# Two-layer attention and convolution transformer with a top-two expert mixture

A Trainium2 kernel in raw Bass, and a series of changes to it. Each change is traced through the code, then its result is given.

Two layers run attention, a gated convolution branch and an output projection, with a dense feed-forward block in the first layer; a router then sends tokens to eight experts in three rounds of 96 slots each. `sp` streams weights into a five-slot `ring`, `pe` does the matmuls and transposes into eight PSUM banks, `act` evaluates functions and copies banks to scratch, and `dve` does the elementwise work and the sums into `fT`. All engines run at once, and only counting semaphores order them across engines. In the expert loops `at(v, per)` turns a count per expert into a running total over all rounds. Five semaphores start above zero through `dve.sem_inc`, so that waits for earlier work pass in the first expert.

## The inputs

The reference program's inputs, by name, type and shape:

~~~text
x: float32 [1, 256, 1024]
c: float32 [1, 1024]
ctx: float32 [1, 256, 1024]
c_ctx: float32 [1024]
w_ada: float32 [2, 1024, 6144]
b_ada: float32 [2, 6144]
norm1_g: float32 [2, 1024]
w_in: float32 [2, 1024, 1792]
q_norm_g: float32 [2, 64]
k_norm_g: float32 [2, 64]
dw_w: float32 [2, 31, 512]
dw_b: float32 [2, 512]
conv_ln_g: float32 [2, 512]
conv_ln_b: float32 [2, 512]
w_out: float32 [2, 1024, 1024]
norm2_g: float32 [2, 1024]
ffn_w1: float32 [1, 1024, 2816]
ffn_w3: float32 [1, 1024, 2816]
ffn_w2: float32 [1, 2816, 1024]
router_w: float32 [1, 1024, 8]
router_b: float32 [1, 8]
exp_w1: float32 [1, 8, 1024, 2816]
exp_w3: float32 [1, 8, 1024, 2816]
exp_w2: float32 [1, 8, 2816, 1024]
final_g: float32 [1024]
~~~

## The kernel

This version passes the check below. Parts that the changes do not touch are left out, as marked.

~~~python
from contextlib import ExitStack
import concourse.bass as bass
from concourse import mybir
ALU = mybir.AluOpType
ACT = mybir.ActivationFunctionType
F32 = mybir.dt.float32
AX = mybir.AxisListType.X
P = 128
D = 1024
KT = D // P
S = 256
TT = 2 * S
HD = 64
NQ = 512
NC = 4
INW = 1792
TAPS = 31
PAD = TAPS // 2
FF = 2816
NF = FF // P
NE = 8
EPS = 1e-6
C = 96
ROUNDS = -(-S // C)
BIG = 1000.0
SLOTS = 5
SLOT = 2 * 3 * D
OFF = [s * SLOT for s in range(SLOTS)]
TAIL = OFF[4] + SLOT
RING = TAIL + 3 * D
MOE0 = 41
CONSTS = ["ident", "mean_d", "mean_head", "mean_conv", "rot", "halves", "before", "ones"]
COS = len(CONSTS) * P
SIN = COS + S
IOTA = SIN + S
REV = IOTA + 3 * C
NCONST = REV + NE
def tiles_in(k):
    return 3 if (MOE0 + k) % SLOTS == 4 else 2
FIRST = [sum(tiles_in(i) for i in range(k)) for k in range(11)]
assert FIRST[10] == NF
def backbone(nc, t, out):
    with ExitStack() as ctx:
        def sb(name, cols, rows=P):
            return ctx.enter_context(nc.sbuf_tensor(name, [rows, cols], F32))
        def sem(name):
            return ctx.enter_context(nc.semaphore(name))
# ... lines 48 to 69 left out
        bank = [ctx.enter_context(nc.psum_tensor(f"bank{i}", [P, 512], F32)) for i in range(8)]
# ... lines 71 to 73 left out
        def const(name):
            i = CONSTS.index(name) * P
            return con[:, i:i + P]
# ... lines 77 to 112 left out
        L = [{n: sem(f"{n}_{l}") for n in names} for l in range(2)]
# ... lines 114 to 130 left out
        def k_major(w, a, b):
            return w.rearrange("(k p) n -> p k n", p=P)[:, :, a:b]
        def slot(n, k, w, at=0):
            a = OFF[n % SLOTS] + at
            return ring[:, a:a + k * w].rearrange("p (k n) -> p k n", k=k)
        fills = []
        def fill(parts, free):
            n = len(fills)
            fills.append(([(slot(n, k, w, at), src) for k, w, at, src in parts], free))
            return n
        F = [{}, {}]
        for l in range(2):
            m = L[l]
            def ada(n):
                fill([(KT, 768, 0, k_major(t["w_ada"][l], 768 * n, 768 * (n + 1)))], (m["mod_mm"], n + 1))
# ... lines 146 to 170 left out
        def arrived(eng, n):
            eng.wait_ge(filled[n % SLOTS], landed[n])
        def units(l):
            u = [(c, hh, qt, 0, 0) for c in range(NC) for hh in range(2) for qt in range(2)]
            if l == 0:
                u += [(c, hh, qt, 2, 1) for c in range(NC) for hh in range(2) for qt in range(2)]
            return u
# ... lines 178 to 180 left out
        def _(sp):
# ... lines 182 to 199 left out
            def expert_fill(k, e):
                s = (MOE0 + k) % SLOTS
                w = tiles_in(k) * P
                a, f = OFF[s], FIRST[k] * P
                for i, name in enumerate(["exp_w1", "exp_w3"]):
                    src = t[name][0, e].rearrange("(k p) n -> p k n", p=P)[:, :, f:f + w]
                    dst = ring[:, a + i * KT * w:a + (i + 1) * KT * w].rearrange("p (k n) -> p k n", k=KT)
                    sp.dma_start(dst, src).then_inc(filled[s], 16)
                src = t["exp_w2"][0, e][f:f + w, :].rearrange("(k p) n -> p k n", p=P)
                dst = ring[:, a + 2 * KT * w:a + 3 * KT * w].rearrange("p (k n) -> p k n", n=D)
                sp.dma_start(dst, src).then_inc(filled[s], 16)
            for r in range(ROUNDS):
                base = NE * r
                for k in range(SLOTS):
                    if r == 0:
                        n = MOE0 + k - SLOTS
                        sp.wait_ge(*fills[n][1])
                        if (MOE0 + k) % SLOTS == 4:
                            sp.wait_ge(L[1]["mix_ready"], NC)
                    else:
                        sp.wait_ge(w2_mm, NF * (base - 1) + FIRST[k + SLOTS + 1])
                    expert_fill(k, 0)
                with sp.Fori(0, NE - 1) as e:
                    for k in range(SLOTS, 2 * SLOTS):
                        sp.wait_ge(w2_mm, NF * e + (NF * base + FIRST[k - SLOTS + 1]))
                        expert_fill(k, e)
                    for k in range(SLOTS):
                        sp.wait_ge(w2_mm, NF * e + (NF * base + FIRST[k + SLOTS + 1]))
                        expert_fill(k, e + 1)
                for k in range(SLOTS, 2 * SLOTS):
                    sp.wait_ge(w2_mm, NF * (base + NE - 1) + FIRST[k - SLOTS + 1])
                    expert_fill(k, NE - 1)
            for n in range(2):
# ... lines 233 to 236 left out
        def _(pe):
# ... lines 238 to 251 left out
            def modulate(l, part):
                m = L[l]
                if l == 0 and part == 0:
                    pe.wait_ge(silu_ready, 1)
                for n in part:
                    arrived(pe, F[l]["ada"][n])
                    w = slot(F[l]["ada"][n], KT, 768)
                    for j in range(6):
                        col = 2 * (6 * n + j)
                        for k in range(KT):
                            i = mm(bank[6][:, col:col + 2], w[:, k, j * P:(j + 1) * P], silu_cv[:, k, :],
                                   start=(k == 0), stop=(k == KT - 1))
                    i.then_inc(m["mod_mm"], 1)
            def norm_stats(sq, st, T):
                for k in range(KT):
                    pe.wait_ge(sq, k + 1)
                    i = mm(bank[4][:, 0:T], const("mean_d"), hv[:, k, 0:T], start=(k == 0), stop=(k == KT - 1))
                i.then_inc(st, 1)
            for l in range(2):
                m = L[l]
                ns = len(segs[l])
                TQ = ns * S
                if l == 0:
                    pe.wait_ge(silu_ready, 2)
                modulate(l, range(3))
                if l == 1:
                    pe.wait_ge(x2, 2 * KT)
                norm_stats(m["sq1"], m["st1"], TT)
                pe.wait_ge(m["h1_ready"], 2 * KT)
                arrived(pe, F[l]["qkv"])
                w = slot(F[l]["qkv"], KT, 768)
                for i_ in range(7):
                    if i_ < 5:
                        j = i_
                        T = TQ if j < 4 else TT
                        if j >= 2:
                            pe.wait_ge(m["qk_sq"], j - 1)
                            pe.wait_ge(m["qk_raw"], j - 1)
                        for k in range(KT):
                            i = mm(bank[j % 2][:, 0:T], w[:, k, j * P:(j + 1) * P], hv[:, k, 0:T],
                                   start=(k == 0), stop=(k == KT - 1))
                        i.then_inc(m["qk_mm"], 1)
                    j = i_ - 1
                    if 0 <= j < 5:
                        T = TQ if j < 4 else TT
                        pe.wait_ge(m["qk_sq"], j + 1)
                        if j >= 2:
                            pe.wait_ge(m["qk_rstd"], j - 1)
                        mm(bank[2 + j % 2][:, 0:T], const("mean_head"), tmpA[j % 2][:, 0:T],
                           start=True, stop=True).then_inc(m["qk_stat"], 1)
                    j = i_ - 2
                    if 0 <= j < 5:
                        pe.wait_ge(m["qk_norm"], j + 1)
                        if j >= 2:
                            pe.wait_ge(m["roped"], j - 1)
# ... lines 307 to 312 left out
                i.then_inc(m["v_mm"], 1)
                for c in range(NC):
                    arrived(pe, F[l]["u"][c // 2])
                    w = slot(F[l]["u"][c // 2], 2 * KT, 256)
                    if c == 0:
                        pe.wait_ge(m["qk_raw"], 5)
                        pe.wait_ge(m["qk_sq"], 5)
                        pe.wait_ge(m["qk_rstd"], 5)
                    if c >= 2:
                        pe.wait_ge(m["glu"], c - 1)
                    for half in range(2):
                        for k in range(KT):
                            i = mm(bank[2 * half + c % 2][:, 0:TQ],
# ... lines 326 to 331 left out
                U = units(l)
                pe.wait_ge(m["glu"], NC)
                pe.wait_ge(m["ks_ready"], 1)
                pe.wait_ge(m["v_ready"], 1)
                for st in range(len(U) + 2):
# ... lines 337 to 357 left out
                    if 0 <= u < len(U):
# ... lines 359 to 369 left out
                        i.then_inc(m["pv_mm"], 1)
                pe.wait_ge(m["conv_step"], NC * TAPS)
                for c in range(NC):
                    i = mm(bank[7][:, 0:TQ], const("mean_conv"), acc[c][:, 0:TQ], start=(c == 0), stop=(c == 3))
                i.then_inc(m["mean_mm"], 1)
                pe.wait_ge(m["mod_ready"], 2)
                for c in range(NC):
                    pe.wait_ge(m["ln_sq"], c + 1)
                    i = mm(bank[6][:, 0:TQ], const("mean_conv"), (tmpA + tmpB)[c][:, 0:TQ],
                           start=(c == 0), stop=(c == 3))
                i.then_inc(m["var_mm"], 1)
                pe.wait_ge(m["exp_done"], len(U))
                pe.wait_ge(m["pt_ready"], len(U))
                pe.wait_ge(m["o_ready"], len(U) // 4)
                pe.wait_ge(m["mix_ready"], NC)
                for j in range(KT):
                    arrived(pe, F[l]["wo"][j // 4])
# ... lines 387 to 396 left out
                if l == 0:
                    for n in range(NF):
                        arrived(pe, F[0]["w13"][n // 2])
                        w = slot(F[0]["w13"][n // 2], 2 * KT, 256)
                        if n >= 2:
                            pe.wait_ge(a_ready, n - 1)
                        for half in range(2):
                            for k in range(KT):
                                i = mm(bank[2 * half + n % 2][:, :], w[:, half * KT + k, (n % 2) * P:(n % 2 + 1) * P],
                                       hv[:, k, :], start=(k == 0), stop=(k == KT - 1))
                        i.then_inc(f_mm, 1)
                    pe.wait_ge(a_ready, NF)
                    for d in range(KT):
                        arrived(pe, F[0]["w2"][d // 2])
                        w = slot(F[0]["w2"][d // 2], NF, 256)
                        if d >= 2:
                            pe.wait_ge(x2, 2 * (d - 1))
                        for n in range(NF):
                            i = mm(bank[4 + d % 2][:, :], w[:, n, (d % 2) * P:(d % 2 + 1) * P], aT[n],
                                   start=(n == 0), stop=(n == NF - 1))
                        i.then_inc(y_mm, 1)
            for b in range(4):
# ... lines 419 to 425 left out
            for n in range(2):
                for k in range(KT):
                    i = mm(bank[4][:, n * NE:(n + 1) * NE], hv[:, k, n * P:(n + 1) * P],
                           rw[:, k * NE:(k + 1) * NE], start=(k == 0), stop=(k == KT - 1))
            i.then_inc(lg_mm, 1)
            pe.wait_ge(mask_ready, 1)
            mask = [small[:, 0:NE], small[:, NE:2 * NE]]
            mm(bank[5][:, 0:NE], const("before"), mask[0], start=True, stop=True)
            mm(bank[5][:, NE:2 * NE], const("before"), mask[1], start=True, stop=False)
            mm(bank[5][:, NE:2 * NE], const("ones"), mask[0], start=False, stop=True).then_inc(pos_mm, 1)
            pe.wait_ge(tok_ready, 4)
            pe.wait_ge(pos_ready, 1)
            def expert(e, base):
                def at(v, per):
                    return per * e + (per * base + v)
                pe.wait_ge(sel_ready, at(1, 1))
                pe.wait_ge(ytok_ready, at(1, 2))
                for half in range(2):
                    for c in range(4):
                        for n in range(2):
                            k = half * 4 + c
                            i = mm(bank[4 + half][:, c * C:(c + 1) * C], h2tok[:, n, k * P:(k + 1) * P],
                                   sel[:, n, :], start=(n == 0), stop=(n == 1))
                    i.then_inc(g_mm, 1)
                def second(n, k, j):
                    s = (MOE0 + k) % SLOTS
                    w = tiles_in(k)
                    a = OFF[s] + 2 * KT * w * P + j * D
                    pe.wait_ge(ea_ready, at(n + 3, NF))
                    if n == 0:
                        pe.wait_ge(yT_ready, at(1, 2))
                    for d in range(KT):
                        i = mm(bank[2 + d // 4][:, (d % 4) * C:(d % 4 + 1) * C], ring[:, a + d * P:a + (d + 1) * P],
                               ae[n % 2], start=(n == 0 and d % 4 == 0), stop=(n == NF - 1),
                               skip_group_check=True)
                    i.then_inc(w2_mm, 1)
                pe.wait_ge(xg_ready, at(2, 2))
                prev = None
                for k in range(2 * SLOTS):
                    s = (MOE0 + k) % SLOTS
                    w = tiles_in(k) * P
                    a = OFF[s]
                    pe.wait_ge(filled[s], at(level[s] + 48 * (k // SLOTS + 1), 96))
                    for j in range(tiles_in(k)):
                        n = FIRST[k] + j
                        pe.wait_ge(ea_ready, at(n + 1, NF))
                        for half in range(2):
                            for q in range(KT):
                                col = a + (half * KT + q) * w + j * P
                                i = mm(bank[n % 2][:, half * C:(half + 1) * C], ring[:, col:col + P], xg[:, q, :],
                                       start=(q == 0), stop=(q == KT - 1))
                        i.then_inc(eh_mm, 1)
                        if prev is not None:
                            second(*prev)
                        prev = (n, k, j)
                        if n == 6:
                            pe.wait_ge(acc_done, at(1, 4))
                            for q in range(2):
                                i = pe.transpose(bank[6][0:C, q * P:(q + 1) * P], selg[:, q, :], ident)
                            i.then_inc(st_mm, 1)
                second(*prev)
                for half in range(2):
                    pe.wait_ge(yT_ready, at(half + 2, 2))
                    for c in range(4):
                        i = pe.transpose(bank[4 + half][0:C, c * P:(c + 1) * P], yT[:, half * 4 + c, :], ident)
                    i.then_inc(yt_mm, 1)
                pe.wait_ge(sgt_ready, at(1, 1))
                for pr in range(4):
                    pe.wait_ge(ytok_ready, at(pr // 2 + 2, 2))
                    if pr >= 2:
                        pe.wait_ge(acc_done, at(pr, 4))
                    for c in range(2):
                        k = 2 * pr + c
                        i = mm(bank[6 + pr % 2][:, c * S:(c + 1) * S], ytok[:, k * P:(k + 1) * P], sgT,
                               start=True, stop=True)
                    i.then_inc(sc_e, 1)
            for r in range(ROUNDS):
                with pe.Fori(0, NE) as e:
                    expert(e, NE * r)
            for k in range(KT):
                pe.wait_ge(sqf, k + 1)
                i = mm(bank[4][:, 0:S], const("mean_d"), hv[:, k, 0:S], start=(k == 0), stop=(k == KT - 1))
            i.then_inc(stf, 1)
# ... lines 509 to 515 left out
        def _(act):
# ... lines 517 to 526 left out
            act.dma_start(rb[:, :], t["router_b"][0:1, :].partition_broadcast(P)
                          if False else t["router_b"][0:1, :].to_broadcast([P, NE])).then_inc(vec_in, 16)
            f = act.activation
            def root(dst, bank_, T, stat, n, done):
                act.wait_ge(stat, n)
                f(dst[:, 0:T], bank_[:, 0:T], ACT.Sqrt, bias=eps[:, 0:1]).then_inc(done, 1)
# ... lines 533 to 539 left out
            def shift(m, l, which, done, ready):
                n = 0
                for c in range(KT):
                    for sg in ([0, 1] if which == 0 else segs[l]):
                        act.wait_ge(m[done], n + 1)
                        h = hv[:, c, sg * S:(sg + 1) * S]
                        f(h, h, ACT.Identity, bias=mods[l][:, 24 * which + c, sg:sg + 1]).then_inc(m[ready], 1)
                        n += 1
            for l in range(2):
                m = L[l]
                ns = len(segs[l])
                TQ = ns * S
                if l == 0:
                    act.wait_ge(xt_mm, KT)
                    act.wait_ge(xt_ready, KT)
                for c in range(KT):
                    if l == 1:
                        act.wait_ge(x2, 2 * c + 2)
                    f(hv[:, c, :], xv[:, c, :], ACT.Square).then_inc(m["sq1"], 1)
                root(rstd, bank[4], TT, m["st1"], 1, m["root1"])
                act.wait_ge(m["mod_ready"], 1)
                shift(m, l, 0, "scaled1", "h1_ready")
                for st in range(6):
                    j = st
                    if j < 5:
                        T = TQ if j < 4 else TT
                        act.wait_ge(m["qk_mm"], j + 1)
                        if j >= 2:
                            act.wait_ge(m["qk_stat"], j - 1)
                        f(tmpA[j % 2][:, 0:T], bank[j % 2][:, 0:T], ACT.Square).then_inc(m["qk_sq"], 1)
                    j = st - 1
                    if j >= 0:
                        if j == 0:
                            act.wait_ge(m["scaled1"], 2 * KT)
                        else:
                            act.wait_ge(m["qk_norm"], j)
                        root(rstd, bank[2 + j % 2], TQ if j < 4 else TT, m["qk_stat"], j + 1, m["qk_root"])
                act.wait_ge(m["v_mm"], 1)
                f(scr[:, 3072:3584], bank[7][:, :], ACT.Copy).then_inc(m["v_ready"], 1)
                act.wait_ge(m["qk_stat"], 5)
                for c in range(NC):
                    act.wait_ge(m["u_mm"], c + 1)
                    if c >= 2:
                        act.wait_ge(m["glu"], c - 1)
                    f(tmpA[c % 2][:, 0:TQ], bank[2 + c % 2][:, 0:TQ], ACT.Sigmoid).then_inc(m["u_sig"], 1)
                act.wait_ge(m["ks_mm"], 1)
                f(kswap, bank[5][:, :], ACT.Copy).then_inc(m["ks_ready"], 1)
                U = units(l)
                act.wait_ge(m["glu"], NC)
                act.wait_ge(m["roped"], 5)
                for st in range(len(U) + 2):
                    if st < len(U):
                        act.wait_ge(m["nb_ready"], st + 1)
                        if st >= 2:
                            act.wait_ge(m["pt_mm"], st - 1)
                        n = TT - U[st][3] * P
                        f(tmpA[st % 2][:, 0:n], bank[st % 2][:, 0:n], ACT.Exp, bias=att[:, 32 + st:33 + st],
                          scale=HD ** -0.5, accum_out=att[:, 64 + st:65 + st]).then_inc(m["exp_done"], 1)
                    u = st - 1
                    if 0 <= u < len(U):
                        n = TT - U[u][3] * P
                        act.wait_ge(m["pt_mm"], u + 1)
                        if u >= 2:
                            act.wait_ge(m["pv_mm"], u - 1)
                        f(tmpB[u % 2][:, 0:n], bank[2 + u % 2][:, 0:n], ACT.Copy).then_inc(m["pt_ready"], 1)
                    u = st - 2
                    if 0 <= u < len(U) and u % 4 == 3:
                        c, _, _, _, sg = U[u]
                        act.wait_ge(m["pv_mm"], u + 1)
                        f(hv[:, c, sg * S:(sg + 1) * S], bank[4 + (u // 4) % 2][:, 0:S],
                          ACT.Copy).then_inc(m["o_ready"], 1)
                act.wait_ge(m["pt_mm"], len(U))
                act.wait_ge(m["pv_mm"], len(U))
                for c in range(NC):
                    act.wait_ge(m["centred"], c + 1)
                    f((tmpA + tmpB)[c][:, 0:TQ], acc[c][:, 0:TQ], ACT.Square).then_inc(m["ln_sq"], 1)
                root(rstd, bank[6], TQ, m["var_mm"], 1, m["ln_root"])
                for c in range(NC):
                    act.wait_ge(m["ln_scaled"], c + 1)
                    f(hv[:, NC + c, 0:TQ], acc[c][:, 0:TQ], ACT.Silu, bias=vec2[:, 48 + 4 * l + c:49 + 4 * l + c],
                      scale=vec2[:, 40 + 4 * l + c:41 + 4 * l + c]).then_inc(m["mix_ready"], 1)
                act.wait_ge(m["wo_mm"], KT)
                for c in range(KT):
                    act.wait_ge(m["x1"], ns * (c + 1))
                    f(hv[:, c, 0:TQ], xv[:, c, 0:TQ], ACT.Square).then_inc(m["sq2"], 1)
                act.wait_ge(m["ln_scaled"], NC)
                root(rstd, bank[4], TQ, m["st2"], 1, m["root2"])
                shift(m, l, 1, "scaled2", "h2_ready")
                if l == 0:
                    for n in range(NF):
                        act.wait_ge(f_mm, n + 1)
                        f(aT[n], bank[n % 2][:, :], ACT.Silu).then_inc(f_silu, 1)
            for b in range(4):
                act.wait_ge(tok_mm, b + 1)
                f(scr[:, b * 512:(b + 1) * 512], bank[b][:, :], ACT.Copy).then_inc(tok_ready, 1)
            for n in range(2):
                act.wait_ge(dm_ready, n + 1)
                f(rt[:, 80 * n + 74:80 * n + 75], rt[:, 80 * n + 73:80 * n + 74], ACT.Exp).then_inc(ed_ready, 1)
            def expert(e, base):
                def at(v, per):
                    return per * e + (per * base + v)
                for half in range(2):
                    act.wait_ge(g_mm, at(half + 1, 2))
                    f(scr[:, 4096 + half * 4 * C:4096 + (half + 1) * 4 * C], bank[4 + half][:, 0:4 * C],
                      ACT.Copy).then_inc(xg_ready, 1)
                for n in range(NF):
                    act.wait_ge(eh_mm, at(n + 1, NF))
                    if n >= 2:
                        act.wait_ge(w2_mm, at(n - 1, NF))
                    f(ae[n % 2], bank[n % 2][:, 0:C], ACT.Silu).then_inc(e_silu, 1)
                    if n == 8:
                        act.wait_ge(st_mm, at(2, 1))
                        f(sgT, bank[6][0:C, 0:S], ACT.Copy).then_inc(sgt_ready, 1)
                act.wait_ge(w2_mm, at(NF, NF))
                for half in range(2):
                    f(scr[:, 5120 + half * 4 * C:5120 + (half + 1) * 4 * C], bank[2 + half][:, 0:4 * C],
                      ACT.Copy).then_inc(yT_ready, 1)
                for half in range(2):
                    act.wait_ge(yt_mm, at(half + 1, 2))
                    f(ytok[:, half * 512:(half + 1) * 512], bank[4 + half][0:C, :],
                      ACT.Copy).then_inc(ytok_ready, 1)
            for r in range(ROUNDS):
                with act.Fori(0, NE) as e:
                    expert(e, NE * r)
            for c in range(KT):
                act.wait_ge(xf, c + 1)
                f(hv[:, c, 0:S], xv[:, c, 0:S], ACT.Square).then_inc(sqf, 1)
            root(frstd, bank[4], S, stf, 1, rootf)
            for b in range(4):
                act.wait_ge(ot_mm, b + 1)
# ... lines 670 to 672 left out
        def _(dve):
            chain = [0]
            def link(ins):
                chain[0] += 1
                ins.then_inc(dve_chain, 1)
                dve.wait_ge(dve_chain, chain[0])
# ... lines 679 to 685 left out
            def scale(m, l, which, src, done, T):
                link(dve.reciprocal(rstd[:, 0:T], rstd[:, 0:T]))
                for c in range(KT):
                    for sg in range(T // S):
                        x = xv[:, c, sg * S:(sg + 1) * S]
                        stt(out=hv[:, c, sg * S:(sg + 1) * S], in0=x, scalar=gains[l][which][:, c, sg:sg + 1],
                            in1=rstd[:, sg * S:(sg + 1) * S], op0=ALU.mult, op1=ALU.mult).then_inc(m[done], 1)
            def residual(ps, l, c, gate, sg, done):
                x = xv[:, c, sg * S:(sg + 1) * S]
                stt(out=x, in0=ps[:, sg * S:(sg + 1) * S], scalar=mods[l][:, gate + c, sg:sg + 1],
                    in1=x, op0=ALU.mult, op1=ALU.add).then_inc(done, 1)
            def modulation(l, part):
                m = L[l]
                dve.wait_ge(m["mod_mm"], 8 if part else 3)
                a, b = (18, 48) if part else (0, 18)
                bias = vec1[:, l * 48 + a:l * 48 + b].rearrange("p (m v) -> p m v", v=1).to_broadcast([P, b - a, 2])
# ... lines 702 to 709 left out
            for l in range(2):
                m = L[l]
                ns = len(segs[l])
                TQ = ns * S
                modulation(l, 0)
                dve.wait_ge(m["root1"], 1)
                if l == 0:
                    dve.wait_ge(xt_ready, KT)
# ... lines 718 to 721 left out
                for st in range(7):
                    if st < 5:
                        j = st
                        T = TQ if j < 4 else TT
                        dve.wait_ge(m["qk_sq"], j + 1)
                        g = qk_g[:, 2 * l + j // 4:2 * l + j // 4 + 1]
                        ts(qn[j][:, 0:T], bank[j % 2][:, 0:T], g, None, ALU.mult).then_inc(m["qk_raw"], 1)
                    j = st - 1
                    if 0 <= j < 5:
                        T = TQ if j < 4 else TT
                        dve.wait_ge(m["qk_root"], j + 1)
                        dve.reciprocal(rstd[:, 0:T], rstd[:, 0:T]).then_inc(m["qk_rstd"], 1)
                        dve.wait_ge(m["qk_rstd"], j + 1)
                        dve.wait_ge(m["qk_raw"], j + 1)
                        tt(qn[j][:, 0:T], qn[j][:, 0:T], rstd[:, 0:T], ALU.mult).then_inc(m["qk_norm"], 1)
                    j = st - 2
                    if 0 <= j < 5:
                        dve.wait_ge(m["qk_norm"], j + 1)
                        if j >= 2:
                            dve.wait_ge(m["roped"], j - 1)
                        tt(tmpB[j % 2][:, 0:S], qn[j][:, 0:S], cos, ALU.mult)
                        dve.wait_ge(m["qk_rot"], j + 1)
                        link(tt(tmpB[j % 2][:, S:TT], bank[4 + j % 2][:, 0:S], sin, ALU.mult))
                        tt(qn[j][:, 0:S], tmpB[j % 2][:, 0:S], tmpB[j % 2][:, S:TT], ALU.add).then_inc(m["roped"], 1)
                for c in range(NC):
                    dve.wait_ge(m["u_sig"], c + 1)
# ... lines 748 to 769 left out
                U = units(l)
# ... lines 771 to 787 left out
                dve.wait_ge(m["mean_mm"], 1)
                dve.wait_ge(m["conv_step"], NC * TAPS)
                for c in range(NC):
                    tt(acc[c][:, 0:TQ], acc[c][:, 0:TQ], bank[7][:, 0:TQ], ALU.subtract).then_inc(m["centred"], 1)
                dve.wait_ge(m["centred"], NC)
                dve.wait_ge(m["ln_root"], 1)
                link(dve.reciprocal(rstd[:, 0:TQ], rstd[:, 0:TQ]))
                for c in range(NC):
                    tt(acc[c][:, 0:TQ], acc[c][:, 0:TQ], rstd[:, 0:TQ], ALU.mult).then_inc(m["ln_scaled"], 1)
                for c in range(KT):
                    dve.wait_ge(m["wo_mm"], c + 1)
                    for sg in segs[l]:
                        residual(bank[c % 4], l, c, 16, sg, m["x1"])
                dve.wait_ge(m["x1"], ns * KT)
                dve.wait_ge(m["root2"], 1)
                scale(m, l, 1, "x1", "scaled2", TQ)
                if l == 0:
# ... lines 805 to 807 left out
                    for c in range(KT):
                        dve.wait_ge(y_mm, c + 1)
                        for sg in (0, 1):
                            residual(bank[4 + c % 2], 0, c, 40, sg, x2)
                    dve.wait_ge(x2, 2 * KT)
            dve.wait_ge(tok_mm, 4)
            dve.memset(scr[:, 2048:4096], 0.0)
# ... lines 815 to 817 left out
            cv = comb[:, :].rearrange("p (e n) -> p e n", n=2)
            rev = con[:, REV:REV + NE]
            dve.wait_ge(lg_mm, 1)
            for n in range(2):
                b = 80 * n
                lg, r1, s1, lg2, r2, s2, t1 = (rt[:, b + 8 * i:b + 8 * i + 8] for i in range(7))
                m1, q1, m2, q2, dm, ed, den, g1, g2 = (rt[:, b + i:b + i + 1] for i in (64, 65, 66, 67, 73, 74, 75, 76, 77))
                link(tt(lg, bank[4][:, n * NE:(n + 1) * NE], rb[:, :], ALU.add))
                link(dve.reduce_max(m1, lg, AX))
                link(stt(out=r1, in0=lg, scalar=m1, in1=rev, op0=ALU.is_equal, op1=ALU.mult))
# ... lines 828 to 834 left out
                tt(dm, m2, m1, ALU.subtract).then_inc(dm_ready, 1)
                i = tt(small[:, n * NE:(n + 1) * NE], s1, s2, ALU.add)
                if n == 1:
                    i.then_inc(mask_ready, 1)
# ... lines 839 to 842 left out
                link(ts(t1, s1, g1, None, ALU.mult))
                link(stt(out=cv[:, 0:NE, n], in0=s2, scalar=g2, in1=t1, op0=ALU.mult, op1=ALU.add))
            dve.wait_ge(mask_ready, 1)
            dve.wait_ge(pos_mm, 1)
            for n in range(2):
                far = rt[:, 80 * n:80 * n + 8]
                link(ts(far, small[:, n * NE:(n + 1) * NE], -BIG, BIG, ALU.mult, ALU.add))
                i = tt(pv[:, 0:NE, n], bank[5][:, n * NE:(n + 1) * NE], far, ALU.add)
                if n == 0:
                    link(i)
            i.then_inc(pos_ready, 1)
            dve.wait_ge(pos_ready, 1)
            link(dve.memset(cur[:, :], 0.0))
            dve.sem_inc(ea_ready, 2)
            for ahead in (ytok_ready, yT_ready, acc_done, st_mm):
                dve.sem_inc(ahead, 1)
            def select(e, r, step):
                dve.tensor_copy(cur[:, 0:2], pv[:, bass.ds(e, 1), :].rearrange("p a n -> p (a n)")
                                ).then_inc(cur_ready, 1)
                dve.tensor_copy(cur[:, 2:4], cv[:, bass.ds(e, 1), :].rearrange("p a n -> p (a n)")
                                ).then_inc(cur_ready, 1)
                dve.wait_ge(cur_ready, step)
                iota = con[:, IOTA + r * C:IOTA + (r + 1) * C]
                for n in range(2):
                    ts(sel[:, n, :], iota, cur[:, n:n + 1], None, ALU.is_equal)
                    i = ts(selg[:, n, :], iota, cur[:, n:n + 1], cur[:, 2 + n:3 + n], ALU.is_equal, ALU.mult)
                i.then_inc(sel_ready, 1)
            def expert(e, r, base):
                def at(v, per):
                    return per * e + (per * base + v)
                for n in range(NF):
                    dve.wait_ge(e_silu, at(n + 1, NF))
                    tt(ae[n % 2], ae[n % 2], bank[n % 2][:, C:2 * C], ALU.mult).then_inc(ea_ready, 1)
                for pr in range(4):
                    dve.wait_ge(sc_e, at(pr + 1, 4))
                    dst = fT[:, 2 * pr:2 * pr + 2, :]
                    tt(dst, dst, bank[6 + pr % 2][:, :].rearrange("p (c t) -> p c t", c=2),
                       ALU.add).then_inc(acc_done, 1)
            for r in range(ROUNDS):
                with dve.Fori(0, NE) as e:
                    base = NE * r
                    dve.wait_ge(st_mm, e + (base + 1))
                    select(e, r, 2 * e + (2 * base + 2))
                    expert(e, r, base)
            dve.wait_ge(acc_done, 4 * NE * ROUNDS + 1)
            for c in range(KT):
                x = xv[:, c, 0:S]
                stt(out=x, in0=fT[:, c, :], scalar=mods[1][:, 40 + c, 0:1], in1=x,
                    op0=ALU.mult, op1=ALU.add).then_inc(xf, 1)
            dve.wait_ge(xf, KT)
            dve.wait_ge(rootf, 1)
            link(dve.reciprocal(frstd, frstd))
            for c in range(KT):
                stt(out=hv[:, c, 0:S], in0=xv[:, c, 0:S], scalar=vec1[:, 112 + c:113 + c], in1=frstd,
                    op0=ALU.mult, op1=ALU.mult).then_inc(outn, 1)
def tables():
    import numpy as np
# ... lines 900 to 917 left out
    cols += [np.broadcast_to(np.arange(3 * C, dtype=np.float32), (P, 3 * C)),
             np.broadcast_to(np.arange(NE, 0, -1, dtype=np.float32), (P, NE))]
    return np.ascontiguousarray(np.concatenate(cols, axis=1), dtype=np.float32)
_INS = ["x", "c", "ctx", "c_ctx", "w_ada", "b_ada", "norm1_g", "w_in", "q_norm_g", "k_norm_g", "dw_w", "dw_b",
        "conv_ln_g", "conv_ln_b", "w_out", "norm2_g", "ffn_w1", "ffn_w3", "ffn_w2", "router_w", "router_b",
        "exp_w1", "exp_w3", "exp_w2", "final_g"]
def kernel(**inputs):
# ... lines 925 to 931 left out
    for name, a in host.items():
        arrays[f"in_{name}"] = a
        t[name] = nc.dram_tensor(f"in_{name}", a.shape, F32, kind="ExternalInput").ap()
    out = nc.dram_tensor("out", [1, S, D], F32, kind="ExternalOutput").ap()
# ... lines 936 to 939 left out
~~~

## The check

Each version is built for the chip and then run in the instruction-level simulator with its race detector on. The run must end, and the outputs must be finite and agree with the reference within bounds. A version can fail by a data race (a PSUM bank conflict among them), a semaphore race, a deadlock, NaN or inf, wrong values, a read of memory that it has not written, or a refusal by the build. The simulator fills memory that was never written with NaN and refuses most reads of bytes that still belong to an earlier tile.

## Change 1, to the kernel above

This one passes the check and is taken as given; later changes start from it.

~~~diff
--- before.py
+++ after.py
@@ -439,7 +439,7 @@
                 def at(v, per):
                     return per * e + (per * base + v)
                 pe.wait_ge(sel_ready, at(1, 1))
-                pe.wait_ge(ytok_ready, at(1, 2))
+                pe.wait_ge(ytok_ready, at(0, 2))
                 for half in range(2):
                     for c in range(4):
                         for n in range(2):
~~~

## Change 2, on top of change 1

~~~diff
--- before.py
+++ after.py
@@ -479,21 +479,21 @@
                             second(*prev)
                         prev = (n, k, j)
                         if n == 6:
-                            pe.wait_ge(acc_done, at(1, 4))
+                            pe.wait_ge(acc_done, at(0, 4))
                             for q in range(2):
                                 i = pe.transpose(bank[6][0:C, q * P:(q + 1) * P], selg[:, q, :], ident)
                             i.then_inc(st_mm, 1)
                 second(*prev)
                 for half in range(2):
-                    pe.wait_ge(yT_ready, at(half + 2, 2))
+                    pe.wait_ge(yT_ready, at(half + 1, 2))
                     for c in range(4):
                         i = pe.transpose(bank[4 + half][0:C, c * P:(c + 1) * P], yT[:, half * 4 + c, :], ident)
                     i.then_inc(yt_mm, 1)
                 pe.wait_ge(sgt_ready, at(1, 1))
                 for pr in range(4):
-                    pe.wait_ge(ytok_ready, at(pr // 2 + 2, 2))
+                    pe.wait_ge(ytok_ready, at(pr // 2 + 1, 2))
                     if pr >= 2:
-                        pe.wait_ge(acc_done, at(pr, 4))
+                        pe.wait_ge(acc_done, at(pr - 1, 4))
                     for c in range(2):
                         k = 2 * pr + c
                         i = mm(bank[6 + pr % 2][:, c * S:(c + 1) * S], ytok[:, k * P:(k + 1) * P], sgT,
@@ -640,6 +640,7 @@
                     return per * e + (per * base + v)
                 for half in range(2):
                     act.wait_ge(g_mm, at(half + 1, 2))
+                    act.wait_ge(eh_mm, at(0, NF))
                     f(scr[:, 4096 + half * 4 * C:4096 + (half + 1) * 4 * C], bank[4 + half][:, 0:4 * C],
                       ACT.Copy).then_inc(xg_ready, 1)
                 for n in range(NF):
@@ -648,7 +649,7 @@
                         act.wait_ge(w2_mm, at(n - 1, NF))
                     f(ae[n % 2], bank[n % 2][:, 0:C], ACT.Silu).then_inc(e_silu, 1)
                     if n == 8:
-                        act.wait_ge(st_mm, at(2, 1))
+                        act.wait_ge(st_mm, at(1, 1))
                         f(sgT, bank[6][0:C, 0:S], ACT.Copy).then_inc(sgt_ready, 1)
                 act.wait_ge(w2_mm, at(NF, NF))
                 for half in range(2):
~~~

Several expert-loop waits on `acc_done`, `yT_ready`, `ytok_ready` and `st_mm` drop by one count, the initial `dve.sem_inc(ahead, 1)` stays, and `act` gains a wait on `eh_mm`. Two things are to be checked: whether each transpose of `yT` starts after this expert's copy of that half, and whether the copy from `bank[6]` into `sgT` starts after this expert's transposes of `selg`.

`dve.sem_inc(ahead, 1)` puts `yT_ready` at 1 before the first expert, and `act` adds one per half of `yT`. With g experts finished the count is 2g + 1. The transposes now wait `at(half + 1, 2)`: 2g + 1 for half 0 and 2g + 2 for half 1. In the first expert half 0 needs 1, which is already there. `act` starts copying `bank[2]` into `yT` at `w2_mm` 22, raised by the last matmul of `second(*prev)`, directly in front of the transposes. Nothing orders that write against the read of half 0, and half 1 passes once half 0 alone is copied.

`st_mm` also starts at 1, so `at(1, 1)` passes early. The copy into `sgT` still follows `eh_mm` at 22g + 9, whose matmul is issued behind the transposes of n == 6; the Trainium skill's TensorE page says matmuls complete in program order. This place holds. The scatter waits on `ytok_ready` and `acc_done` are short by one too, but stand after the `yT` reads.

Verdict: it fails with a data race.

Result: the version failed with a data race.

~~~text
RaceCondition: Single-core race (core 0)
WRITE(scratch) without proper synchronization with prior op READ(scratch) which is PE instruction #2752, but this WRITE is only synchronized with PE instructions through #2751.
Prior Instruction I-4056 :  PE Matmult wait:S[yT_ready]>=R[PE_tmp_3449] out=[dt.float32@bank4_set:[[512, 96], [1, 128]]] in=[dt.float32@constants_set:[[1832, 128], [1, 128]], dt.float32@scratch_set+5120:[[8192, 128], [1, 96]]] start_tensor_calc=True stop_tensor_calc=True is_transpose=True tile_size=(128, 128) tile_position=(0, 0) 
Current Instruction I-6398 : ACT Activation wait:S[w2_mm]>=R[Activation_tmp_6392] out=[dt.float32@scratch_set+5120:[[8192, 128], [1, 384]]] in=[dt.float32@bank2_set:[[512, 128], [1, 384]], 0, 1, 0] func=ActivationFunctionType.Copy  update:S[yT_ready]++1
~~~

## Change 3, on top of change 1

~~~diff
--- before.py
+++ after.py
@@ -453,7 +453,7 @@
                     a = OFF[s] + 2 * KT * w * P + j * D
                     pe.wait_ge(ea_ready, at(n + 3, NF))
                     if n == 0:
-                        pe.wait_ge(yT_ready, at(1, 2))
+                        pe.wait_ge(yT_ready, at(0, 2))
                     for d in range(KT):
                         i = mm(bank[2 + d // 4][:, (d % 4) * C:(d % 4 + 1) * C], ring[:, a + d * P:a + (d + 1) * P],
                                ae[n % 2], start=(n == 0 and d % 4 == 0), stop=(n == NF - 1),
@@ -479,21 +479,21 @@
                             second(*prev)
                         prev = (n, k, j)
                         if n == 6:
-                            pe.wait_ge(acc_done, at(1, 4))
+                            pe.wait_ge(acc_done, at(0, 4))
                             for q in range(2):
                                 i = pe.transpose(bank[6][0:C, q * P:(q + 1) * P], selg[:, q, :], ident)
                             i.then_inc(st_mm, 1)
                 second(*prev)
                 for half in range(2):
-                    pe.wait_ge(yT_ready, at(half + 2, 2))
+                    pe.wait_ge(yT_ready, at(half + 1, 2))
                     for c in range(4):
                         i = pe.transpose(bank[4 + half][0:C, c * P:(c + 1) * P], yT[:, half * 4 + c, :], ident)
                     i.then_inc(yt_mm, 1)
                 pe.wait_ge(sgt_ready, at(1, 1))
                 for pr in range(4):
-                    pe.wait_ge(ytok_ready, at(pr // 2 + 2, 2))
+                    pe.wait_ge(ytok_ready, at(pr // 2 + 1, 2))
                     if pr >= 2:
-                        pe.wait_ge(acc_done, at(pr, 4))
+                        pe.wait_ge(acc_done, at(pr - 1, 4))
                     for c in range(2):
                         k = 2 * pr + c
                         i = mm(bank[6 + pr % 2][:, c * S:(c + 1) * S], ytok[:, k * P:(k + 1) * P], sgT,
@@ -640,6 +640,7 @@
                     return per * e + (per * base + v)
                 for half in range(2):
                     act.wait_ge(g_mm, at(half + 1, 2))
+                    act.wait_ge(eh_mm, at(0, NF))
                     f(scr[:, 4096 + half * 4 * C:4096 + (half + 1) * 4 * C], bank[4 + half][:, 0:4 * C],
                       ACT.Copy).then_inc(xg_ready, 1)
                 for n in range(NF):
@@ -881,10 +882,11 @@
             for r in range(ROUNDS):
                 with dve.Fori(0, NE) as e:
                     base = NE * r
-                    dve.wait_ge(st_mm, e + (base + 1))
+                    dve.wait_ge(st_mm, e + base)
+                    dve.wait_ge(sel_ready, e + base)
                     select(e, r, 2 * e + (2 * base + 2))
                     expert(e, r, base)
-            dve.wait_ge(acc_done, 4 * NE * ROUNDS + 1)
+            dve.wait_ge(acc_done, 4 * NE * ROUNDS)
             for c in range(KT):
                 x = xv[:, c, 0:S]
                 stt(out=x, in0=fT[:, c, :], scalar=mods[1][:, 40 + c, 0:1], in1=x,
~~~

Most expert-loop waits on `yT_ready`, `ytok_ready`, `acc_done` and `st_mm` drop by one count, the initial increments stay, and waits on `eh_mm` and `sel_ready` are added. Two things are to be checked: whether the final `acc_done` wait covers the last add into `fT` before it is read, and whether `yT` and `ytok` hold this expert's copies when `pe` reads them.

`acc_done` starts at 1 and gains 4 per expert over 8 experts and 3 rounds, ending at 97. `dve.wait_ge(acc_done, 4 * NE * ROUNDS)` asks for 96, which 95 adds reach. The 96th add writes `fT[:, 6:8, :]`, read by the closing `stt` loop at c = 6 and 7, so this count does not cover it. It stands behind all 24 experts, so the first expert decides sooner.

`yT_ready` also starts at 1. In the first expert the transposes wait `at(half + 1, 2)`, which is 1 for half 0 and 2 for half 1. The first is met before `act` has copied anything. The copy of `bank[2]` into `yT` begins at `w2_mm` 22, raised by the last matmul of `second(*prev)`, and `pe` goes straight on to the transposes. The read of half 0 and its write are therefore unordered. `ytok_ready` repeats the fault: pr 0 and 1 need only 1, which the initial increment gives, but those matmuls come after the `yT` transposes.

Verdict: it fails with a data race.

Result: the version failed with a data race.

~~~text
RaceCondition: Single-core race (core 0)
WRITE(scratch) without proper synchronization with prior op READ(scratch) which is PE instruction #2752, but this WRITE is only synchronized with PE instructions through #2751.
Prior Instruction I-4056 :  PE Matmult wait:S[yT_ready]>=R[PE_tmp_4053] out=[dt.float32@bank4_set:[[512, 96], [1, 128]]] in=[dt.float32@constants_set:[[1832, 128], [1, 128]], dt.float32@scratch_set+5120:[[8192, 128], [1, 96]]] start_tensor_calc=True stop_tensor_calc=True is_transpose=True tile_size=(128, 128) tile_position=(0, 0) 
Current Instruction I-6398 : ACT Activation wait:S[w2_mm]>=R[Activation_tmp_6392] out=[dt.float32@scratch_set+5120:[[8192, 128], [1, 384]]] in=[dt.float32@bank2_set:[[512, 128], [1, 384]], 0, 1, 0] func=ActivationFunctionType.Copy  update:S[yT_ready]++1
~~~

## Change 4, on top of change 1

~~~diff
--- before.py
+++ after.py
@@ -274,8 +274,6 @@
                 if l == 0:
                     pe.wait_ge(silu_ready, 2)
                 modulate(l, range(3))
-                if l == 1:
-                    pe.wait_ge(x2, 2 * KT)
                 norm_stats(m["sq1"], m["st1"], TT)
                 pe.wait_ge(m["h1_ready"], 2 * KT)
                 arrived(pe, F[l]["qkv"])
@@ -453,7 +451,7 @@
                     a = OFF[s] + 2 * KT * w * P + j * D
                     pe.wait_ge(ea_ready, at(n + 3, NF))
                     if n == 0:
-                        pe.wait_ge(yT_ready, at(1, 2))
+                        pe.wait_ge(yT_ready, at(0, 2))
                     for d in range(KT):
                         i = mm(bank[2 + d // 4][:, (d % 4) * C:(d % 4 + 1) * C], ring[:, a + d * P:a + (d + 1) * P],
                                ae[n % 2], start=(n == 0 and d % 4 == 0), stop=(n == NF - 1),
@@ -479,21 +477,21 @@
                             second(*prev)
                         prev = (n, k, j)
                         if n == 6:
-                            pe.wait_ge(acc_done, at(1, 4))
+                            pe.wait_ge(acc_done, at(0, 4))
                             for q in range(2):
                                 i = pe.transpose(bank[6][0:C, q * P:(q + 1) * P], selg[:, q, :], ident)
                             i.then_inc(st_mm, 1)
                 second(*prev)
                 for half in range(2):
-                    pe.wait_ge(yT_ready, at(half + 2, 2))
+                    pe.wait_ge(yT_ready, at(half + 1, 2))
                     for c in range(4):
                         i = pe.transpose(bank[4 + half][0:C, c * P:(c + 1) * P], yT[:, half * 4 + c, :], ident)
                     i.then_inc(yt_mm, 1)
                 pe.wait_ge(sgt_ready, at(1, 1))
                 for pr in range(4):
-                    pe.wait_ge(ytok_ready, at(pr // 2 + 2, 2))
+                    pe.wait_ge(ytok_ready, at(pr // 2 + 1, 2))
                     if pr >= 2:
-                        pe.wait_ge(acc_done, at(pr, 4))
+                        pe.wait_ge(acc_done, at(pr - 1, 4))
                     for c in range(2):
                         k = 2 * pr + c
                         i = mm(bank[6 + pr % 2][:, c * S:(c + 1) * S], ytok[:, k * P:(k + 1) * P], sgT,
@@ -640,6 +638,7 @@
                     return per * e + (per * base + v)
                 for half in range(2):
                     act.wait_ge(g_mm, at(half + 1, 2))
+                    act.wait_ge(eh_mm, at(0, NF))
                     f(scr[:, 4096 + half * 4 * C:4096 + (half + 1) * 4 * C], bank[4 + half][:, 0:4 * C],
                       ACT.Copy).then_inc(xg_ready, 1)
                 for n in range(NF):
@@ -648,7 +647,7 @@
                         act.wait_ge(w2_mm, at(n - 1, NF))
                     f(ae[n % 2], bank[n % 2][:, 0:C], ACT.Silu).then_inc(e_silu, 1)
                     if n == 8:
-                        act.wait_ge(st_mm, at(2, 1))
+                        act.wait_ge(st_mm, at(1, 1))
                         f(sgT, bank[6][0:C, 0:S], ACT.Copy).then_inc(sgt_ready, 1)
                 act.wait_ge(w2_mm, at(NF, NF))
                 for half in range(2):
@@ -854,8 +853,6 @@
             dve.wait_ge(pos_ready, 1)
             link(dve.memset(cur[:, :], 0.0))
             dve.sem_inc(ea_ready, 2)
-            for ahead in (ytok_ready, yT_ready, acc_done, st_mm):
-                dve.sem_inc(ahead, 1)
             def select(e, r, step):
                 dve.tensor_copy(cur[:, 0:2], pv[:, bass.ds(e, 1), :].rearrange("p a n -> p (a n)")
                                 ).then_inc(cur_ready, 1)
@@ -881,10 +878,11 @@
             for r in range(ROUNDS):
                 with dve.Fori(0, NE) as e:
                     base = NE * r
-                    dve.wait_ge(st_mm, e + (base + 1))
+                    dve.wait_ge(st_mm, e + base)
+                    dve.wait_ge(sel_ready, e + base)
                     select(e, r, 2 * e + (2 * base + 2))
                     expert(e, r, base)
-            dve.wait_ge(acc_done, 4 * NE * ROUNDS + 1)
+            dve.wait_ge(acc_done, 4 * NE * ROUNDS)
             for c in range(KT):
                 x = xv[:, c, 0:S]
                 stt(out=x, in0=fT[:, c, :], scalar=mods[1][:, 40 + c, 0:1], in1=x,
~~~

The initial increments of four semaphores go, their waits drop by one count, waits on `eh_mm` and `sel_ready` are added, and the `x2` wait before `norm_stats` is removed. Two things are to be checked: whether the lowered waits still order every expert's buffer handoffs, and whether `residual` has finished reading `bank[4]` before the second layer's `norm_stats` writes it.

With the initial increments gone, g finished experts leave `yT_ready` and `ytok_ready` at 2g, `acc_done` at 4g and `st_mm` at g. `second` waits 2g before refilling `bank[2]` and `bank[3]`, the `yT` transposes wait 2g + 1 and 2g + 2, and the scatters wait the same on `ytok_ready`. Refilling `bank[6]` and `bank[7]` at pr 2 and 3 waits 4g + 1 and 4g + 2, the adds that read them. `sgT` is copied at `st_mm` g + 1, and the final `acc_done` is 96, all 24 × 4 adds. The handoffs hold.

In layer 0 `residual(bank[4 + c % 2], ...)` reads `bank[4]` for c = 6, raising `x2` to 13 and 14. The last `x2` wait on `pe` is `2 * (d - 1)` at d = 7, which is 12. `modulate` adds only `arrived` waits on weight loads. `norm_stats` then writes `bank[4]` at k = 0 behind `sq1` 1, and `act` raises that at `x2` 2. Both reads for c = 6 can still be unfinished. By the Trainium skill's PSUM page, two engines in one bank and quadrant collide.

Verdict: it fails with a data race.

Result: the version failed with a data race.

~~~text
PsumBankConflict: PSUM bank conflict (core 0): PE WRITE(bank4) and the earlier DVE READ(bank4) both use PSUM bank 4, partitions 0-31, and nothing orders them: the earlier instruction is DVE instruction #391 and engine PE is only synchronized with DVE instructions through #389. Two engines may not access one 2048-byte PSUM bank within the same 32-partition quadrant at the same time, reads included and whether or not their bytes overlap (here partitions 0-127 on DVE and 0-127 on PE): the bank is one single-ported RAM per partition and the hardware does not arbitrate. On trn2 the NEFF runs to completion and NRT reports TRAINIUM_NC_ERROR_TYPE_PSUM_COLLISION (NRT_EXEC_COMPLETED_WITH_ERR, code 1004), a colliding read can return corrupted data and a colliding Activation or DVE write is mostly dropped; measured for every pairing of a PE write, an Activation read or write and a DVE read or write in one block, clean across quadrants and across banks. Order the two with a semaphore wait, or put them on different banks. (neuron-cc's scheduler fences such pairs, in a pass concourse does not run; Tile serializes the accesses to each PSUM bank.)
[cut]
~~~

## Change 5, on top of change 1

~~~diff
--- before.py
+++ after.py
@@ -479,7 +479,7 @@
                             second(*prev)
                         prev = (n, k, j)
                         if n == 6:
-                            pe.wait_ge(acc_done, at(1, 4))
+                            pe.wait_ge(acc_done, at(0, 4))
                             for q in range(2):
                                 i = pe.transpose(bank[6][0:C, q * P:(q + 1) * P], selg[:, q, :], ident)
                             i.then_inc(st_mm, 1)
@@ -491,9 +491,9 @@
                     i.then_inc(yt_mm, 1)
                 pe.wait_ge(sgt_ready, at(1, 1))
                 for pr in range(4):
-                    pe.wait_ge(ytok_ready, at(pr // 2 + 2, 2))
+                    pe.wait_ge(ytok_ready, at(pr // 2 + 1, 2))
                     if pr >= 2:
-                        pe.wait_ge(acc_done, at(pr, 4))
+                        pe.wait_ge(acc_done, at(pr - 1, 4))
                     for c in range(2):
                         k = 2 * pr + c
                         i = mm(bank[6 + pr % 2][:, c * S:(c + 1) * S], ytok[:, k * P:(k + 1) * P], sgT,
@@ -640,6 +640,7 @@
                     return per * e + (per * base + v)
                 for half in range(2):
                     act.wait_ge(g_mm, at(half + 1, 2))
+                    act.wait_ge(eh_mm, at(0, NF))
                     f(scr[:, 4096 + half * 4 * C:4096 + (half + 1) * 4 * C], bank[4 + half][:, 0:4 * C],
                       ACT.Copy).then_inc(xg_ready, 1)
                 for n in range(NF):
@@ -648,7 +649,7 @@
                         act.wait_ge(w2_mm, at(n - 1, NF))
                     f(ae[n % 2], bank[n % 2][:, 0:C], ACT.Silu).then_inc(e_silu, 1)
                     if n == 8:
-                        act.wait_ge(st_mm, at(2, 1))
+                        act.wait_ge(st_mm, at(1, 1))
                         f(sgT, bank[6][0:C, 0:S], ACT.Copy).then_inc(sgt_ready, 1)
                 act.wait_ge(w2_mm, at(NF, NF))
                 for half in range(2):
~~~

The waits on `acc_done` in `pe`, on `ytok_ready` before the scatter matmuls and on `st_mm` in `act` drop by one count, the initial increments stay, and `act` gains a wait on `eh_mm`. Two things are to be checked: whether `sgT` is copied from `bank[6]` after this expert's transposes, and whether each scatter matmul reads a half of `ytok` that this expert has already written.

`st_mm` starts at 1 and gains one per expert, so with g experts finished it is g + 1 and `act.wait_ge(st_mm, at(1, 1))` passes at once. The copy into `sgT` sits at n == 8, behind `eh_mm` at 22g + 9. `pe` issues the `selg` transposes at n == 6, in front of the matmul that raises this count, and the Trainium skill's TensorE page says matmuls complete in program order. The copy follows the transposes.

`ytok_ready` also starts at 1 and gains two per expert, so it enters this one at 2g + 1. The scatters wait `at(pr // 2 + 1, 2)`: 2g + 1 for pr 0 and 1, 2g + 2 for pr 2 and 3. In the first expert pr 0 needs 1, already there. `act` writes the first half of `ytok` after `yt_mm` 1, raised by transposes issued earlier on `pe`; `sgt_ready` concerns only `sgT`. The matmul's read of `ytok` and that write are unordered. At pr 2, `acc_done` at 4g + 1 likewise passes before the add has read `bank[6]`, but pr 0 is reached first.

Verdict: it fails with a data race.

Result: the version failed with a data race.

~~~text
RaceCondition: Single-core race (core 0)
WRITE(scratch) without proper synchronization with prior op READ(scratch) which is PE instruction #2760, but this WRITE is only synchronized with PE instructions through #2755.
Prior Instruction I-4069 :  PE Matmult wait:S[ytok_ready]>=R[PE_tmp_3449] out=[dt.float32@bank6_set:[[512, 128], [1, 256]]] in=[dt.float32@scratch_set+7680:[[8192, 96], [1, 256]], dt.float32@scratch_set+6144:[[8192, 96], [1, 128]]] start_tensor_calc=True stop_tensor_calc=True tile_size=(128, 128) tile_position=(0, 0) 
Current Instruction I-6407 : ACT Activation wait:S[yt_mm]>=R[Activation_tmp_6279] out=[dt.float32@scratch_set+6144:[[8192, 96], [1, 512]]] in=[dt.float32@bank4_set:[[512, 96], [1, 512]], 0, 1, 0] func=ActivationFunctionType.Copy  update:S[ytok_ready]++1
~~~
